# A change to a kernel

A Trainium2 kernel in raw Bass. Each change is traced through the code before it is run; then its result is given, and at the end why.

## The inputs

From the reference program:

~~~python
D_MODEL = 1024
BATCH = 1
SEQ = 128
DEPTH = 2
DEC_BATCH = 1
DEC_SEQ = 256
PAST_LEN = 128
GRID_W = 64
N_Q_HEADS = 8
N_KV_HEADS = 2
GQA_GROUP = N_Q_HEADS // N_KV_HEADS
HEAD_DIM = 64
AXIS_DIM = HEAD_DIM // 2
ATTN_WIDTH = N_Q_HEADS * HEAD_DIM
KV_WIDTH = N_KV_HEADS * HEAD_DIM
ROPE_THETA = 10000.0
Q_BLOCK = 128
HGRN_HEADS = 4
HGRN_K = 128
HGRN_V = 128
HGRN_WIDTH = HGRN_HEADS * HGRN_K
HGRN_CHUNK = 64
N_EXPERTS = 16
N_GROUPS = 4
EXPERTS_PER_GROUP = N_EXPERTS // N_GROUPS
TOP_K = 2
D_FF = 512
EPS = 1e-6
IN_WIDTHS = (ATTN_WIDTH, KV_WIDTH, KV_WIDTH, HGRN_WIDTH, HGRN_WIDTH, HGRN_WIDTH, HGRN_WIDTH, HGRN_WIDTH, D_MODEL, D_MODEL)
IN_COLS = ATTN_WIDTH + 2 * KV_WIDTH + 5 * HGRN_WIDTH + 2 * D_MODEL
kernel_name = 'hybrid_gqa_hgrn2_moe_diffusion_step'
F32 = jnp.float32
_drawn_inputs = setup_inputs
def setup_inputs(seed: int = 0) -> dict:
    key = jax.random.key(seed)
    ks = jax.random.split(key, 32)
    def nrm(k, shape, scale=1.0):
        return jax.random.normal(k, shape, F32) * scale
    return {
        'x_prompt': nrm(ks[0], (BATCH, SEQ, D_MODEL)),
        'x_sample': nrm(ks[1], (DEC_BATCH, DEC_SEQ, D_MODEL)),
        'cache_k': nrm(ks[2], (DEC_BATCH, DEPTH, N_KV_HEADS, PAST_LEN, HEAD_DIM)),
        'cache_v': nrm(ks[3], (DEC_BATCH, DEPTH, N_KV_HEADS, PAST_LEN, HEAD_DIM)),
        'state_fwd': nrm(ks[4], (DEC_BATCH, DEPTH, HGRN_HEADS, HGRN_K, HGRN_V), 0.5),
        'state_bwd': nrm(ks[5], (DEC_BATCH, DEPTH, HGRN_HEADS, HGRN_K, HGRN_V), 0.5),
        'c': nrm(ks[6], (DEC_BATCH, D_MODEL)),
        'c_ctx': nrm(ks[7], (D_MODEL,)),
        'norm1_w': 1.0 + nrm(ks[8], (DEPTH, D_MODEL), 0.02),
        'norm2_w': 1.0 + nrm(ks[9], (DEPTH, D_MODEL), 0.02),
        'w_mod': nrm(ks[10], (DEPTH, D_MODEL, 6 * D_MODEL), 0.5 * D_MODEL ** -0.5),
        'b_mod': nrm(ks[11], (DEPTH, 6 * D_MODEL), 0.02),
        'w_in': nrm(ks[12], (DEPTH, D_MODEL, IN_COLS), D_MODEL ** -0.5),
        'q_norm_w': 1.0 + nrm(ks[13], (DEPTH, HEAD_DIM), 0.02),
        'k_norm_w': 1.0 + nrm(ks[14], (DEPTH, HEAD_DIM), 0.02),
        'hgrn_lb_fwd': 1.0 + nrm(ks[15], (DEPTH, HGRN_WIDTH), 0.1),
        'hgrn_lb_bwd': 1.0 + nrm(ks[16], (DEPTH, HGRN_WIDTH), 0.1),
        'hgrn_norm_w': 1.0 + nrm(ks[17], (DEPTH, HGRN_V), 0.02),
        'w_br_attn': nrm(ks[18], (DEPTH, ATTN_WIDTH, D_MODEL), ATTN_WIDTH ** -0.5),
        'w_br_hgrn': nrm(ks[19], (DEPTH, HGRN_WIDTH, D_MODEL), HGRN_WIDTH ** -0.5),
        'w_out': nrm(ks[20], (DEPTH, D_MODEL, D_MODEL), D_MODEL ** -0.5),
        'w_router': nrm(ks[21], (D_MODEL, N_EXPERTS), D_MODEL ** -0.5),
        'b_router': nrm(ks[22], (N_EXPERTS,), 0.01),
        'w_exp_gate': nrm(ks[23], (DEPTH, N_EXPERTS, D_MODEL, D_FF), D_MODEL ** -0.5),
        'w_exp_up': nrm(ks[24], (DEPTH, N_EXPERTS, D_MODEL, D_FF), D_MODEL ** -0.5),
        'w_exp_down': nrm(ks[25], (DEPTH, N_EXPERTS, D_FF, D_MODEL), D_FF ** -0.5),
    }
def setup_inputs(seed=0):
    import zlib
    import numpy as np
    out = dict(_drawn_inputs(seed))
    spreads = {}
    factors = {'cache_k': 3.142,
     'state_fwd': 8.0,
     'state_bwd': 8.0,
     'norm1_w': 2.798,
     'q_norm_w': 8.0,
     'k_norm_w': 2.86,
     'hgrn_norm_w': 4.239}
    for name, (base, spread) in spreads.items():
        noise = np.random.default_rng([zlib.crc32(name.encode()), seed]).standard_normal(out[name].shape)
        drawn = base * np.exp(spread * noise) if base else spread * noise
        out[name] = __import__('jax').numpy.asarray(drawn.astype(out[name].dtype))
    for name, factor in factors.items():
        out[name] = (out[name] * factor).astype(out[name].dtype)
    return out
~~~

## The kernel

This version passes the check below. Parts that the changes do not touch are left out, as marked.

~~~python
from contextlib import ExitStack
import numpy as np
import concourse.bass as bass
from concourse import mybir
F32 = mybir.dt.float32
I32 = mybir.dt.int32
U8 = mybir.dt.uint8
ALU = mybir.AluOpType
ACT = mybir.ActivationFunctionType
AX = mybir.AxisListType
P = 128
D = 1024
KC = D // P
NT = 3
TOK = NT * P
DEPTH = 2
NQ, NKV, HD = 8, 2, 64
HH, HK = 4, 128
SEG = HH * NT
NE, NG, EPG = 16, 4, 4
FF = 512
BLK = 64
EPS = 1e-6
# ... lines 24 to 30 left out
MODS = 12
# ... lines 32 to 37 stand in the diff
    for kind in ("q", "kv", "hq", "ff", "fb", "i", "g"):
        units.append((kind, 0))
        if L == 0 and kind in MOD_BEHIND:
            units += [("mod", MOD_BEHIND[kind] + i) for i in range(2)]
# ... lines 42 to 56 left out
COL0 = {("q", 0): 0, ("kv", 0): 512, ("hq", 0): 768, ("ff", 0): 1280, ("fb", 0): 1792, ("i", 0): 2304,
        ("g", 0): 2816, ("ga", 0): 3328, ("ga", 1): 3840, ("gh", 0): 4352, ("gh", 1): 4864}
# ... lines 59 to 73 stand in the diff
GROUP_NO = {lg: n for n, lg in enumerate(ALL_GROUPS)}
# ... lines 75 to 91 left out
LEV_STEPS = NLEV + 1
# ... lines 93 to 98 left out
C_ID, C_TRI, C_ONE, C_IOTA, C_E64, C_OB, C_BEFORE, C_COS, C_SIN, C_SEL = 0, 128, 256, 384, 448, 464, 480, 496, 624, 752
# ... lines 100 to 109 left out
    for cnd in range(2):
# ... lines 111 to 120 left out
    masks = np.zeros((P, LEV_STEPS, P), np.uint8)
# ... lines 122 to 127 left out
def build(nc, a, o):
# ... lines 129 to 132 left out
    with ExitStack() as ctx:
        def sb(name, shape, dt=F32):
            return ctx.enter_context(nc.sbuf_tensor(name, shape, dt))
        def sem(name):
            return ctx.enter_context(nc.semaphore(name))
        ring = sb("ring", [P, 6, 4096])
        xs = sb("xs", [P, NT, D])
        rows_nw = sb("rows_nw", [P, (NT + 1) * D])
        hT_gen = sb("hT_gen", [P, KC * TOK + 9240])
        modb = sb("modb", [P, 3, 2, D])
        hrow = rows_nw[:, 0:NT * D].rearrange("p (t c) -> p t c", t=NT)
        nw = rows_nw[:, NT * D:(NT + 1) * D]
        hT = hT_gen[:, 0:KC * TOK].rearrange("p (k t) -> p k t", k=KC)
# ... lines 146 to 152 stand in the diff
        qnw = sb("qnw", [P, DEPTH, HD])
        knw = sb("knw", [P, DEPTH, HD])
        hnw = sb("hnw", [P, DEPTH, HK])
        cst = sb("cst", [P, KC, 2, 16])
        brow = sb("brow", [P, DEPTH, P])
        wr = sb("wr", [P, KC, NE])
        br = sb("br", [P, NE])
        stat = sb("stat", [P, 96])
# ... lines 161 to 164 left out
        wgt = sb("wgt", [P, 2, NT])
# ... lines 166 to 180 left out
        E = [S[:, 3072:4608], S[:, 4608:6144]]
# ... lines 182 to 199 left out
        gs = E[0][:, 0:768].rearrange("p (b t) -> p b t", b=2)
# ... lines 201 to 226 left out
        results = gen[:, 0:2 * NT * D].rearrange("p (t c d) -> p t c d", t=NT, c=2)
# ... lines 228 to 231 left out
        bank = [pG[0][:, :], pG[1][:, :], pS[:, 0, :], pS[:, 1, :]] + [x[:, :] for x in pX]
        landed = [sem(f"landed{s}") for s in range(9)]
        setup_in = sem("setup_in")
        prow_silu = sem("prow_silu")
        prow_T = sem("prow_T")
        cst_ready = sem("cst_ready")
        lb_ready = sem("lb_ready")
        small_in = sem("small_in")
        x_in = sem("x_in")
        zeroed = sem("zeroed")
        layer_in = sem("layer_in")
        nw_in = sem("nw_in")
        ctx_in = sem("ctx_in")
# ... lines 245 to 252 stand in the diff
        ms_done = sem("ms_done")
        rstd_done = sem("rstd_done")
        h_ready = sem("h_ready")
        hT_made = sem("hT_made")
        hT_v = sem("hT_v")
        hT_a = sem("hT_a")
        group = sem("group")
# ... lines 260 to 328 left out
        e_gate = sem("e_gate")
# ... lines 330 to 342 left out
        yg_in = [sem(f"yg_in{t}") for t in range(NT)]
        x_done = sem("x_done")
# ... lines 345 to 356 left out
        def gno(L, name):
# ... lines 358 to 364 stand in the diff
            "ff": lambda L, i: (f_sig, 2 * HH * L + i + 1),
# ... lines 366 to 370 left out
            "gh": lambda L, i: (gh_ready, KC * L + i + 1),
            "wbh": lambda L, i: (wbh_done, KC * L + i + 1),
            "wo": lambda L, i: (wo_evac, 2 * NT * L + i + 1),
# ... lines 374 to 381 stand in the diff
        def _(sp):
            sp.dma_start(prow[0:8, :], a["c_ctx"].rearrange("(k c) -> k c", k=8)).then_inc(setup_in, 16)
            sp.dma_start(prow[8:16, :], a["c"].rearrange("b (k c) -> (b k) c", k=8)).then_inc(setup_in, 16)
# ... lines 385 to 390 stand in the diff
            def unit(L, name):
                s = UNIT_SLOT[L][UNIT_NO[L][name]]
                kind, i = name
                dst = ring[:, s, :].rearrange("p (k n) -> p k n", k=KC)
                if kind == "mod":
                    c0 = 512 * (i % MODS)
                    src = a["w_mod"][i // MODS].rearrange("(k p) n -> p k n", p=P)[:, :, c0:c0 + 512]
                elif kind == "wba" or kind == "wbh":
                    dst = ring[:, s, :].rearrange("p (k n) -> p k n", k=4)
                    src = a["w_br_attn" if kind == "wba" else "w_br_hgrn"][L].rearrange("(k p) n -> p k n", p=P)
                elif kind == "wo":
                    src = a["w_out"][L].rearrange("(k p) n -> p k n", p=P)[:, :, 512 * i:512 * (i + 1)]
                else:
                    width = 256 if kind == "kv" else 512
                    c0 = COL0[name]
                    dst = dst[:, :, 0:width]
                    src = a["w_in"][L].rearrange("(k p) n -> p k n", p=P)[:, :, c0:c0 + width]
                sp.dma_start(dst, src).then_inc(landed[s], 16)
# ... lines 409 to 421 left out
            for L in range(DEPTH):
# ... lines 423 to 465 left out
                def behind(p, c0, c):
# ... lines 467 to 470 left out
                    sp.wait_ge(e_up, p * 2 + (L * NE + c0 + 1))
                    expert(L, e, s0, 1)
                    sp.wait_ge(e_down, p * 2 + (L * NE + c0 + 1))
                    sp.wait_ge(v_pe, sp.snap(ov) * 4 + V0)
# ... lines 475 to 482 left out
            sp.wait_ge(x_done, NT * (DEPTH - 1) + 1)
            sp.dma_start(y_prompt[0], xs[:, 0, :]).then_inc(out_done, 16)
            for t in range(1, NT):
                sp.wait_ge(x_done, NT * (DEPTH - 1) + t + 1)
                sp.dma_start(y_sample[0, (t - 1) * P:t * P, :], xs[:, t, :]).then_inc(out_done, 16)
            sp.wait_ge(out_done, 16 * NT)
            sp.wait_ge(st_stored, 16 * 2 * DEPTH)
            sp.wait_ge(kv_stored, 16 * 2 * DEPTH)
        @block.gpsimd
        def _(pool):
            own = [0]
            def link(ins):
# ... lines 495 to 503 stand in the diff
                    pool.dma_start(modb[:, dst, cnd, :], src.broadcast_to([P, D])).then_inc(s, 16)
            def mean_root(s, n, stat0, width, done):
                pool.wait_ge(s, n)
                return pool.tensor_tensor(stat[:, stat0:stat0 + width], stat[:, stat0:stat0 + width],
                                          half[:, 0:width], ALU.pow).then_inc(done, 1)
# ... lines 509 to 527 stand in the diff
                    pool.dma_start(Kd[:, 3, :, u, :], ck).then_inc(ctx_in, 16)
                pool.dma_start(Vt[:, 3, :].rearrange("p (g d) -> p g d", g=NKV),
# ... lines 530 to 536 stand in the diff
                    r0 = 16 + 8 * n
                    mean_root(qk_ms, 2 * NT * L + n + 1, r0, heads, pool_own)
# ... lines 539 to 583 left out
                for t in range(NT):
                    pool.wait_ge(sg_mul, NT * L + t + 1)
                    s4 = sg[:, t, :].rearrange("p (h v) -> p h v", h=HH)
                    pool.tensor_tensor(s4, s4, bc(hnw[:, L, :], [P, HH, HK], 1), ALU.mult).then_inc(sg_ready, 1)
# ... lines 588 to 594 stand in the diff
                pool.wait_ge(st_ready, 4 * (L + 1))
# ... lines 596 to 602 stand in the diff
                pool.wait_ge(route_ready, L + 1)
                for t in range(NT):
                    for c in range(2):
                        pool.indirect_dma_start(x_scr[:, :], bass.IndirectOffsetOnAxis(ap=idx[:, c, t:t + 1], axis=0),
                                                hrow[:, t, :], None).then_inc(x_put, 16)
# ... lines 608 to 615 left out
                with pool.Fori(1, NLOAD // 2) as p:
# ... lines 617 to 627 stand in the diff
                        pool.indirect_dma_start(results[:, t, c, :], None, y_scr[:, :],
                                                bass.IndirectOffsetOnAxis(ap=idx[:, c, t:t + 1], axis=0)
                                                ).then_inc(yg_in[t], 16)
        @block.scalar
        def _(act):
            def sync_group(L, name):
                act.wait_ge(group, gno(L, name) + 1)
                return bank[gno(L, name) % 2]
# ... lines 636 to 660 stand in the diff
            def mods_behind(L, kind):
                if L == 0 and kind in MOD_BEHIND:
# ... lines 663 to 665 left out
                    mod_store(L, m)
                    mod_store(L, m + 1)
            def hT_half(n, t):
# ... lines 669 to 685 stand in the diff
                    act.activation(hrow[:, t, :], xs[:, t, :], ACT.Square,
                                   accum_out=stat[:, t:t + 1]).then_inc(sq_done, 1)
# ... lines 688 to 690 left out
            def att(L, k):
                if k < ATT_STEPS:
                    nk = P if k % NT == 0 else 3 * P
                    c0 = 80 + 8 * (k % 2)
# ... lines 695 to 697 left out
                    for u in range(2):
                        act.activation(prob[:, k % 2, u, 0:nk], bank[2 + u][:, 0:nk], ACT.Exp,
                                       bias=stat[:, c0 + 2 + u:c0 + 3 + u], scale=float(HD) ** -0.5,
                                       accum_out=stat[:, c0 + 4 + u:c0 + 5 + u]).then_inc(at_exp, 1)
# ... lines 702 to 707 left out
            def lev(L, s):
                if s < LEV_STEPS:
                    for side in range(2):
                        act.wait_ge(lv_D, 2 * (NLEV * L + s - 1) + side + 1)
                        x = LR[s % 2][side]
# ... lines 713 to 721 stand in the diff
                                   ACT.Sigmoid).then_inc(sig_done, 1)
# ... lines 723 to 759 left out
                for j in range(KC):
# ... lines 761 to 771 stand in the diff
                    ins = act.activation(dec[:, d, :], Cs[d][:, :, 128], ACT.Exp)
# ... lines 773 to 780 left out
                for d in range(2):
                    dst = (new_sf, new_sb)[d][0, L].rearrange("h k v -> k h v")
                    act.dma_start(dst, St_out[:, d, :, :]).then_inc(st_stored, 16)
                for t in range(NT):
                    act.wait_ge(o_mm, NT * L + t + 1)
                    act.activation(E[0][:, t * 512:(t + 1) * 512], bank[O_BANK[t]], ACT.Square).then_inc(o_sq, 1)
# ... lines 787 to 790 left out
                for j in range(KC):
# ... lines 792 to 794 left out
                    act.activation(gs[:, j % 2, :], ps[:, 0:TOK], ACT.Sigmoid).then_inc(gh_ready, 1)
# ... lines 796 to 840 left out
                    act.wait_ge(e_ydma[j], 32 * (NE // 2) * (L + 1) + Y0)
# ... lines 842 to 847 stand in the diff
            def link(ins):
                own[0] += 1
                ins.then_inc(dve_own, 1)
                dve.wait_ge(dve_own, own[0])
            def sync_group(L, name):
                dve.wait_ge(group, gno(L, name) + 1)
                return bank[gno(L, name) % 2]
# ... lines 855 to 861 left out
            dve.wait_ge(prow_T, 1)
# ... lines 863 to 868 stand in the diff
            link(dve.tensor_tensor(lb4[:, 0], lr[:, 0], lr[:, 1], ALU.max))
            for l in range(DEPTH):
# ... lines 871 to 877 left out
            link(dve.tensor_tensor(lbe[:, 0, :], lbe[:, 1, :], lbe[:, 2, :], ALU.add))
            dve.tensor_tensor(lbT[:, 0].rearrange("p d h -> p (d h)"), lbe[:, 1, :], lbe[:, 1, :], ALU.subtract)
# ... lines 880 to 888 stand in the diff
                link(ins)
            def hT_half(n, t):
# ... lines 891 to 912 stand in the diff
                link(dve.scalar_tensor_tensor(h, x, stat[:, t:t + 1], scale, ALU.mult, ALU.mult))
                dve.tensor_tensor(h, h, shift, ALU.add).then_inc(h_ready, 1)
            def att(L, k):
                if k < ATT_STEPS:
                    nk = P if k % NT == 0 else 3 * P
                    c0 = 80 + 8 * (k % 2)
# ... lines 919 to 963 left out
            def wba(L, j):
# ... lines 965 to 967 left out
            def fin(L, i, dst, src):
                dve.wait_ge(fin_E, 4 * L + i + 1)
                dve.tensor_tensor(dst, dst, src, ALU.mult).then_inc(fin_W, 1)
            def kd_evac(L, i):
# ... lines 972 to 995 stand in the diff
                    isq, t = n < NT, n % NT
                    heads = NQ if isq else NKV
                    ps = sync_group(L, ("q" if isq else "kv", t))
# ... lines 999 to 1006 left out
                    ms = stat[:, 16 + 8 * n:16 + 8 * n + heads]
                    link(dve.tensor_reduce(ms, sq, AX.X, ALU.add))
                    dve.tensor_scalar(ms, ms, 1.0 / HD, EPS, ALU.mult, ALU.add).then_inc(qk_ms, 1)
# ... lines 1010 to 1023 left out
                for d, kind in enumerate(("ff", "fb")):
                    for h in range(HH):
                        dve.wait_ge(f_sig, 2 * HH * L + HH * d + h + 1)
                        x = kg[d][:, h * TOK:(h + 1) * TOK]
                        dve.tensor_scalar(x, x, omT[:, L, d, h:h + 1], lbT[:, L, d, h:h + 1], ALU.mult,
                                          ALU.add).then_inc(f_done, 1)
# ... lines 1030 to 1034 left out
                    dve.tensor_scalar(kg[d], kg[d], -1.0, 1.0, ALU.mult, ALU.add).then_inc(C_ready, 1)
# ... lines 1036 to 1042 left out
                        att(L, ATT_AT[("g", t)])
# ... lines 1044 to 1049 stand in the diff
                for i in range(4):
                    kd_evac(L, i)
                wba(L, 1)
# ... lines 1053 to 1066 left out
                for t in range(NT):
# ... lines 1068 to 1071 left out
                    dve.tensor_scalar(ms, ms, 1.0 / HK, EPS, ALU.mult, ALU.add).then_inc(o_ms, 1)
# ... lines 1073 to 1083 left out
                for j in range(KC):
                    ps = sync_group(L, ("wbh", j))
                    dve.wait_ge(gh_ready, KC * L + j + 1)
# ... lines 1087 to 1093 stand in the diff
                    ps = sync_group(L, ("wo", n))
                    dve.tensor_tensor(wo_tmp[:, n % 2, :], ps, modb[:, 2, min(t, 1), 512 * i:512 * (i + 1)],
# ... lines 1096 to 1098 left out
                    dve.tensor_tensor(x, x, wo_tmp[:, n % 2, :], ALU.add).then_inc(x_mid, 1)
# ... lines 1100 to 1210 left out
                with dve.Fori(0, 6) as p:
# ... lines 1212 to 1227 stand in the diff
                return pe.transpose(out, in_, ident[0:n, 0:n])
            def unit_in(L, name):
                s, n = landed_n(L, name)
                pe.wait_ge(landed[s], n)
                if name[0] in ("wba", "wbh"):
                    return ring[:, s, :].rearrange("p (k n) -> p k n", k=4)
                return ring[:, s, :].rearrange("p (k n) -> p k n", k=KC)
# ... lines 1235 to 1238 left out
            def start_group(L, name):
                n = gno(L, name)
                if n >= 2:
                    bank_read(n - 2)
                return bank[n % 2]
            def finish_group(ins):
                ins.then_inc(group, 1)
            def mod(L, m):
                w = unit_in(L, ("mod", m))
                ps = start_group(L, ("mod", m))
                if m == 0:
                    pe.wait_ge(layer_in, 16 * DEPTH)
# ... lines 1251 to 1259 left out
            def mod_sum(L, m):
                ps = start_group(L, ("ms", m))
                pe.wait_ge(mod_evac, m + 1)
                r = 32 * (m % 2)
                finish_group(pe.matmul(ps[r:r + 32, :], const[:, C_SEL:C_SEL + 32], mod_parts(m),
                                       start=True, stop=True))
            def mods_behind(L, kind):
                if L == 0 and kind in MOD_BEHIND:
                    m = MOD_BEHIND[kind]
                    mod(L, m)
# ... lines 1270 to 1284 stand in the diff
                    ins = pe.matmul(ps[:, 0:width], hT[:, k, t * P:(t + 1) * P], w[:, k, 0:width],
                                    start=(k == 0), stop=(k == KC - 1))
                finish_group(ins)
# ... lines 1288 to 1292 left out
            def norm_turn(n, t):
                pe.wait_ge(h_ready, NT * n + t + 1)
                for hf in range(2):
                    for c in range(4):
                        k = 4 * hf + c
                        ins = transpose(bank[2 + 2 * t + hf][:, P * c:P * (c + 1)], hrow[:, t, P * k:P * (k + 1)])
                    ins.then_inc(hT_made, 1)
            def logits(L, t):
                pe.wait_ge(hT_v, NT * (2 * L + 1) + t + 1)
                pe.wait_ge(hT_a, NT * (2 * L + 1) + t + 1)
# ... lines 1303 to 1383 left out
            def turn(dst, src, n, c0=0):
                for c in range(c0, n):
                    ins = transpose(dst[:, P * c:P * (c + 1)], src[:, P * c:P * (c + 1)])
                return ins
# ... lines 1388 to 1396 stand in the diff
                    pe.wait_ge(e_y, NE * L + 1)
# ... lines 1398 to 1412 stand in the diff
                    rows(L, ("kv", t), w, 256, t)
                w = unit_in(L, ("hq", 0))
# ... lines 1415 to 1445 left out
                for j in range(KC):
                    if j % 4 == 0:
                        w = unit_in(L, ("ga", j // 4))
# ... lines 1449 to 1458 stand in the diff
                    if j == 1:
# ... lines 1460 to 1599 left out
    consts, masks = shape_constants()
# ... lines 1601 to 1606 left out
~~~

## The check

Each version is built for the chip and then run in the instruction-level simulator with its race detector on. The run must end, and the outputs must be finite and agree with the reference within bounds. A version can fail by a data race, a semaphore race, a deadlock, NaN or inf, wrong values, a read of memory that it has not written, or a refusal by the build. The simulator fills memory that was never written with NaN and refuses most reads of bytes that still belong to an earlier tile.

## Change 1, to the kernel above

~~~diff
--- before.py
+++ after.py
@@ -32,6 +32,8 @@
 MOD_FIRST = 4
 MOD_BEHIND = {"hq": 4, "fb": 6}
 MOD_LEV = 8
+COL_MODS = [0, 1, 2, 3, 12, 13, 14, 15]
+ROW_MODS = [m for m in range(DEPTH * MODS) if m not in COL_MODS]
 def mix_units(L):
     lev = [("mod", MOD_LEV * (L + 1) + j) for j in range(KC)]
     units = [("mod", m) for m in range(MOD_FIRST)] if L == 0 else []
@@ -59,15 +61,17 @@
 def mod_groups(first, last):
     return [(kind, m + i) for m in range(first, last, 2) for kind in ("mod", "ms") for i in range(2)]
 def groups(L):
-    gs = [("mod", m) for m in range(MOD_FIRST)] if L == 0 else []
+    def after(m):
+        return ("mc" if m in COL_MODS else "ms", m)
+    gs = [g for m in range(MOD_FIRST) for g in (("mod", m), after(m))] if L == 0 else []
     for kind in ("q", "kv", "hq", "ff", "fb", "i", "g"):
         gs += [(kind, i) for i in range(HH if kind in ("hq", "ff", "fb") else NT)]
         if L == 0 and kind in MOD_BEHIND:
             gs += mod_groups(MOD_BEHIND[kind], MOD_BEHIND[kind] + 2)
     for j in range(KC):
         m = MOD_LEV * (L + 1) + j
-        gs += [("ga", j)] + [("ms", m - 1)] * (j > 0) + [("mod", m)]
-    return (gs + [("ms", m)] + [("wba", j) for j in range(KC)] + [(k, j) for j in range(KC) for k in ("gh", "wbh")]
+        gs += [("ga", j)] + [after(m - 1)] * (j > 0) + [("mod", m)]
+    return (gs + [after(m)] + [("wba", j) for j in range(KC)] + [(k, j) for j in range(KC) for k in ("gh", "wbh")]
             + [("wo", n) for n in range(2 * NT)])
 GROUPS = [groups(L) for L in range(DEPTH)]
 ALL_GROUPS = [(L, g) for L in range(DEPTH) for g in GROUPS[L]]
@@ -146,7 +150,9 @@
         gen = hT_gen[:, KC * TOK:KC * TOK + 9240]
         const = sb("const", [P, NCONST])
         masks = sb("masks", [P, LEV_STEPS, P], U8)
-        prow = sb("prow", [32, P])
+        prow = sb("prow", [48, P])
+        nwT = sb("nwT", [P, DEPTH, KC])
+        modT = sb("modT", [P, DEPTH, 2, KC, 2])
         lbT = sb("lbT", [P, DEPTH, 2, HH])
         omT = sb("omT", [P, DEPTH, 2, HH])
         lbe = sb("lbe", [P, 4, 8])
@@ -245,8 +251,8 @@
         mod_stored = [sem("mod_stored0"), sem("mod_stored1")]
         mod_evac = sem("mod_evac")
         ms_evac = sem("ms_evac")
-        mod_bc = sem("mod_bc")
-        mod_bcv = sem("mod_bcv")
+        mc_evac = sem("mc_evac")
+        y_scaled = sem("y_scaled")
         mods_in = sem("mods_in")
         gate_in = sem("gate_in")
         sq_done = sem("sq_done")
@@ -358,7 +364,8 @@
             return GROUP_NO[L, name]
         EVAC = {
             "mod": lambda L, i: (mod_evac, i + 1),
-            "ms": lambda L, i: (ms_evac, i - MOD_FIRST + 1),
+            "ms": lambda L, i: (ms_evac, ROW_MODS.index(i) + 1),
+            "mc": lambda L, i: (mc_evac, COL_MODS.index(i) + 1),
             "q": lambda L, i: (qkv_evac, 2 * NT * L + i + 1),
             "kv": lambda L, i: (qkv_evac, 2 * NT * L + NT + i + 1),
             "hq": lambda L, i: (hgq_ready, HH * L + i + 1),
@@ -374,8 +381,8 @@
         }
         def mod_parts(m):
             return modb[:, 2, 0, 512 * (m % 2):512 * (m % 2 + 1)]
-        def mods_stored(m):
-            return 32 * (m - MOD_FIRST) // 2
+        def mods_stored(m, parity):
+            return 32 * len([i for i in ROW_MODS if i < m and i % 2 == parity])
         def bc(ap, shape, axis):
             return ap.unsqueeze(axis).broadcast_to(shape)
         @block.sync
@@ -385,6 +392,7 @@
             for d, n in enumerate(("hgrn_lb_fwd", "hgrn_lb_bwd")):
                 sp.dma_start(prow[16 + 8 * d:24 + 8 * d, :],
                              a[n].rearrange("l (h c) -> (l h) c", h=HH)).then_inc(setup_in, 16)
+            sp.dma_start(prow[32:48, :], a["norm1_w"].rearrange("l (k c) -> (l k) c", k=KC)).then_inc(setup_in, 16)
             sp.dma_start(const[:, :], a["consts"]).then_inc(setup_in, 16)
             ov = sp.alloc_register("sp_further")
             sp.reg_mov(ov, 0)
@@ -495,9 +503,8 @@
                 own[0] += 1
                 ins.then_inc(pool_own, 1)
                 pool.wait_ge(pool_own, own[0])
-            def load_norm(L, which):
-                src = a[("norm1_w", "norm2_w")[which]][L:L + 1, :]
-                pool.dma_start(nw[:, :], src.broadcast_to([P, D])).then_inc(nw_in, 16)
+            def load_norm(L):
+                pool.dma_start(nw[:, :], a["norm2_w"][L:L + 1, :].broadcast_to([P, D])).then_inc(nw_in, 16)
             def load_mod(L, v, dst, s):
                 for cnd in range(2):
                     src = mod_scr[L, cnd:cnd + 1, v * D:(v + 1) * D]
@@ -509,19 +516,17 @@
             pool.wait_ge(zeroed, 1)
             for L in range(DEPTH):
                 pool.dma_start(brow[0:6 * D // P, L, :], a["b_mod"][L].rearrange("(r c) -> r c", c=P)).then_inc(layer_in, 16)
-            pool.wait_ge(landed[0], 16)
-            load_norm(0, 0)
-            pool.dma_start(xs[:, 0, :], a["x_prompt"][0]).then_inc(x_in, 16)
-            pool.dma_start(xs[:, 1:3, :], a["x_sample"][0].rearrange("(t p) c -> p t c", p=P)).then_inc(x_in, 16)
-            pool.wait_ge(landed[3], 16)
-            for n, (dst, name, w) in enumerate(((qnw, "q_norm_w", HD), (knw, "k_norm_w", HD), (hnw, "hgrn_norm_w", HK))):
-                for L in range(DEPTH):
-                    pool.dma_start(dst[:, L, :], a[name][L:L + 1, :].broadcast_to([P, w])).then_inc(small_in, 16)
-            pool.dma_start(wr[:, :, :], a["w_router"].rearrange("(p k) e -> p k e", p=P)).then_inc(small_in, 16)
-            pool.dma_start(br[:, :], a["b_router"].rearrange("(a e) -> a e", a=1).broadcast_to([P, NE])).then_inc(small_in, 16)
-            pool.dma_start(masks[:, :, :].rearrange("p s t -> p (s t)"), a["masks"]).then_inc(small_in, 16)
             for L in range(DEPTH):
-                mean_root(ms_done, (NT + 1) * L + 1, 0, NT, rstd_done)
+                for t in range(NT):
+                    mean_root(ms_done, 2 * NT * L + t + 1, t, 1, rstd_done)
+                if L == 0:
+                    pool.wait_ge(landed[3], 16)
+                for n, (dst, name, w) in enumerate(((qnw, "q_norm_w", HD), (knw, "k_norm_w", HD), (hnw, "hgrn_norm_w", HK))):
+                    for L in range(DEPTH):
+                        pool.dma_start(dst[:, L, :], a[name][L:L + 1, :].broadcast_to([P, w])).then_inc(small_in, 16)
+                pool.dma_start(wr[:, :, :], a["w_router"].rearrange("(p k) e -> p k e", p=P)).then_inc(small_in, 16)
+                pool.dma_start(br[:, :], a["b_router"].rearrange("(a e) -> a e", a=1).broadcast_to([P, NE])).then_inc(small_in, 16)
+                pool.dma_start(masks[:, :, :].rearrange("p s t -> p (s t)"), a["masks"]).then_inc(small_in, 16)
                 pool.wait_ge(h_ready, 2 * NT * L + NT)
                 ck = a["cache_k"][0, L].rearrange("g k d -> k g d")
                 for u in range(2):
@@ -530,7 +535,7 @@
                                a["cache_v"][0, L].rearrange("g k d -> k g d")).then_inc(ctx_in, 16)
                 for d, n in enumerate(("state_fwd", "state_bwd")):
                     pool.dma_start(St[:, d, :, :], a[n][0, L].rearrange("h k v -> k h v")).then_inc(ctx_in, 16)
-                load_norm(L, 1)
+                load_norm(L)
                 for n in range(2 * NT):
                     isq, t = n < NT, n % NT
                     heads = NQ if isq else NKV
@@ -588,7 +593,7 @@
                 for t in range(NT):
                     mean_root(o_ms, NT * L + t + 1, 64 + 4 * t, HH, o_rstd)
                 for b in range(2):
-                    pool.wait_ge(mod_stored[b], mods_stored(MOD_LEV * (L + 2)))
+                    pool.wait_ge(mod_stored[b], mods_stored(MOD_LEV * (L + 2), b))
                 load_mod(L, 2, 2, gate_in)
                 pool.wait_ge(group, gno(L, ("wba", KC - 1)) + 1)
                 pool.wait_ge(o_mm, NT * (L + 1))
@@ -596,7 +601,7 @@
                 load_mod(L, 3, 0, mods_in)
                 load_mod(L, 4, 1, mods_in)
                 for t in range(NT):
-                    mean_root(ms_done, (NT + 1) * L + t + 2, t, 1, rstd_done)
+                    mean_root(ms_done, NT * (2 * L + 1) + t + 1, t, 1, rstd_done)
                 pool.wait_ge(x_mid, 2 * NT * (L + 1))
                 load_mod(L, 5, 2, gate_in)
                 pool.wait_ge(x_zero, X0)
@@ -617,11 +622,6 @@
                     for j in range(2):
                         pool.wait_ge(e_xTp, p * 2 + (NLOAD * L + j - 1))
                         load_rows(p * (2 * BLK) + (2 + j) * BLK, xrow[j], x_got[j])
-                if L + 1 < DEPTH:
-                    pool.wait_ge(e_gate, NE * L + 4)
-                    load_norm(L + 1, 0)
-                    load_mod(L + 1, 0, 0, mods_in)
-                    load_mod(L + 1, 1, 1, mods_in)
                 pool.wait_ge(y_all, L + 1)
                 for t in range(NT):
                     for c in range(2):
@@ -636,25 +636,28 @@
             act.sem_inc(e_silu, 1)
             act.sem_inc(e_y, 1)
             act.sem_inc(xo_got, 1)
-            act.wait_ge(setup_in, 16 * 5)
+            act.wait_ge(setup_in, 16 * 6)
             act.activation(prow[0:16, :], prow[0:16, :], ACT.Silu).then_inc(prow_silu, 1)
             act.wait_ge(lb_ready, 1)
             act.activation(lbe[:, 1:3, :], lbe[:, 1:3, :], ACT.Exp).then_inc(lb_ready, 1)
+            act.wait_ge(landed[0], 16)
+            act.dma_start(xs[:, 0, :], a["x_prompt"][0]).then_inc(x_in, 16)
+            act.dma_start(xs[:, 1:3, :], a["x_sample"][0].rearrange("(t p) c -> p t c", p=P)).then_inc(x_in, 16)
             further = act.alloc_register("act_further")
             further_l = act.alloc_register("act_further_layer")
             act.reg_mov(further, 0)
             def mod_copy(L, m):
                 ps = sync_group(L, ("mod", m))
-                if 2 <= m < MOD_FIRST + 2:
-                    act.wait_ge(mod_bc, min(m - 1, MOD_FIRST))
-                elif MOD_FIRST + 2 <= m:
-                    act.wait_ge(mod_stored[m % 2], mods_stored(m - m % 2))
+                if m - 2 in COL_MODS:
+                    act.wait_ge(group, gno(0, ("mc", m - 2)) + 1)
+                elif m >= 2:
+                    act.wait_ge(mod_stored[m % 2], mods_stored(m, m % 2))
                 act.copy(mod_parts(m), ps).then_inc(mod_evac, 1)
             def mod_store(L, m):
                 ps = sync_group(L, ("ms", m))
                 r = 32 * (m % 2)
                 act.copy(mod_parts(m)[r:r + 32, :], ps[r:r + 32, :]).then_inc(ms_evac, 1)
-                act.wait_ge(ms_evac, m - MOD_FIRST + 1)
+                act.wait_ge(ms_evac, ROW_MODS.index(m) + 1)
                 for cnd in range(2):
                     dst = mod_scr[m // MODS, cnd:cnd + 1, 512 * (m % MODS):512 * (m % MODS + 1)]
                     act.dma_start(dst, mod_parts(m)[r + 16 * cnd:r + 16 * cnd + 1, :]).then_inc(mod_stored[m % 2], 16)
@@ -669,17 +672,26 @@
                 act.wait_ge(hT_made, 2 * NT * n + 2 * t + 2)
                 act.copy(hT[:, 4:8, t * P:(t + 1) * P],
                          bank[3 + 2 * t].rearrange("p (k t) -> p k t", k=4)).then_inc(hT_a, 1)
-            def norm1(L):
-                for t in range(NT):
-                    squares = gen[:, D * (2 * NT + t):D * (2 * NT + t + 1)]
-                    if L == 0:
-                        act.wait_ge(x_in, 32)
-                    else:
-                        act.wait_ge(x_done, NT * (L - 1) + t + 1)
-                    act.activation(squares, xs[:, t, :], ACT.Square,
-                                   accum_out=stat[:, t:t + 1]).then_inc(sq_done, 1)
-                for t in range(NT):
-                    hT_half(2 * L, t)
+            def scale_y(L, t):
+                act.wait_ge(yg_in[t], 32 * (L + 1))
+                y0 = results[:, t, 0, :]
+                act.activation(y0, y0, ACT.Identity, scale=wgt[:, 0, t:t + 1]).then_inc(y_scaled, 1)
+            def norm1_square(L, t):
+                if L == 0:
+                    act.wait_ge(x_in, 32)
+                else:
+                    act.wait_ge(x_done, NT * (L - 1) + t + 1)
+                act.activation(gen[:, D * (2 * NT + t):D * (2 * NT + t + 1)], xs[:, t, :], ACT.Square,
+                               accum_out=stat[:, t:t + 1]).then_inc(sq_done, 1)
+            def norm1_out(L, t):
+                cnd = min(t, 1)
+                act.wait_ge(hT_made, 2 * NT * 2 * L + 2 * t + 2)
+                act.wait_ge(mc_evac, MOD_FIRST * (L + 1))
+                for k in range(4, KC):
+                    ins = act.activation(hT[:, k, t * P:(t + 1) * P], bank[3 + 2 * t][:, P * (k - 4):P * (k - 3)],
+                                         ACT.Identity, bias=modT[:, L, 0, k, cnd:cnd + 1],
+                                         scale=modT[:, L, 1, k, cnd:cnd + 1])
+                ins.then_inc(hT_a, 1)
             def norm2(L):
                 for t in range(NT):
                     act.wait_ge(x_mid, 2 * NT * L + 2 * t + 2)
@@ -713,9 +725,19 @@
                         act.activation(x, x, ACT.Exp).then_inc(lv_E, 1)
             for L in range(DEPTH):
                 if L == 0:
-                    for m in range(MOD_FIRST):
+                    for m in range(2):
                         mod_copy(L, m)
-                norm1(L)
+                    for t in range(NT):
+                        norm1_square(L, t)
+                    for m in range(2, MOD_FIRST):
+                        mod_copy(L, m)
+                else:
+                    norm1_square(L, 0)
+                    scale_y(L - 1, 2)
+                    norm1_square(L, 1)
+                    norm1_square(L, 2)
+                for t in range(NT):
+                    norm1_out(L, t)
                 for h in range(HH - 1):
                     sync_group(L, ("hq", h))
                     act.activation(qh[:, h * TOK:(h + 1) * TOK], bank[gno(L, ("hq", h)) % 2][:, 0:TOK],
@@ -761,11 +783,12 @@
                     ps = sync_group(L, ("ga", j))
                     act.activation(mergedT[:, j, :], ps[:, 0:TOK], ACT.Sigmoid).then_inc(ga_ready, 1)
                     m = MOD_LEV * (L + 1) + j
-                    if j > 0:
+                    if j > 0 and m - 1 in ROW_MODS:
                         mod_store(L, m - 1)
                     lev(L, j + 1)
                     mod_copy(L, m)
-                mod_store(L, m)
+                if m in ROW_MODS:
+                    mod_store(L, m)
                 act.wait_ge(lv_mm, LEV_TILES * L + NT * (LEV_STEPS - 1))
                 act.activation(E[1].rearrange("p (s t) -> p s t", s=SEG), Cs[1][:, :, 0:128], ACT.Exp)
                 for d in range(2):
@@ -842,6 +865,8 @@
                 act.wait_ge(v_dma, act.snap(further) * 32 + Y0)
                 act.wait_ge(xo_got, act.snap(further) * 32 + 1)
                 act.sem_inc(y_all, 1)
+                for t in range(2 if L + 1 < DEPTH else NT):
+                    scale_y(L, t)
         @block.vector
         def _(dve):
             own = [0]
@@ -863,6 +888,7 @@
             for cnd in range(2):
                 ins = dve.tensor_copy(cst[:, :, cnd, :], bc(bank[2][:, 8 * cnd:8 * cnd + 8], [P, KC, 16], 2))
             ins.then_inc(cst_ready, 1)
+            dve.tensor_copy(nwT[:, :, :].rearrange("p l k -> p (l k)"), bank[2][:, 32:48])
             link(dve.tensor_copy(lraw[:, :], bank[2][:, 16:32]))
             lr = lraw[:, :].rearrange("p (d l h) -> p l d h", d=2, l=DEPTH)
             lb4 = lbe[:, :, :].rearrange("p n (d h) -> p n d h", d=2)
@@ -880,9 +906,9 @@
             link(dve.tensor_tensor(lbT[:, 1].rearrange("p d h -> p (d h)"), lbe[:, 0, :], lbe[:, 1, :], ALU.subtract))
             link(dve.tensor_scalar(omT[:, :, :, :].rearrange("p l d h -> p (l d h)"),
                                    lbT[:, :, :, :].rearrange("p l d h -> p (l d h)"), -1.0, 1.0, ALU.mult, ALU.add))
-            def norm_scale(n):
-                dve.wait_ge(mods_in, 16 * 4 * n)
-                dve.wait_ge(nw_in, 16 * (n + 1))
+            def norm_scale(L):
+                dve.wait_ge(mods_in, 16 * 4 * (L + 1))
+                dve.wait_ge(nw_in, 16 * (L + 1))
                 for cnd in range(2):
                     ins = dve.scalar_tensor_tensor(modb[:, 1, cnd, :], modb[:, 1, cnd, :], 1.0, nw[:, :],
                                                    ALU.add, ALU.mult)
@@ -891,22 +917,46 @@
                 dve.wait_ge(hT_made, 2 * NT * n + 2 * t + 1)
                 dve.tensor_copy(hT[:, 0:4, t * P:(t + 1) * P],
                                 bank[2 + 2 * t].rearrange("p (k t) -> p k t", k=4)).then_inc(hT_v, 1)
-            def norm1(L):
-                dve.wait_ge(sq_done, NT * (2 * L + 1))
-                dve.tensor_scalar(stat[:, 0:NT], stat[:, 0:NT], 1.0 / D, EPS, ALU.mult, ALU.add).then_inc(ms_done, 1)
-                dve.wait_ge(rstd_done, (NT + 1) * L + 1)
-                for t in range(NT):
-                    cnd = min(t, 1)
-                    link(dve.scalar_tensor_tensor(hrow[:, t, :], xs[:, t, :], stat[:, t:t + 1], modb[:, 1, cnd, :],
-                                                  ALU.mult, ALU.mult))
-                    dve.tensor_tensor(hrow[:, t, :], hrow[:, t, :], modb[:, 0, cnd, :], ALU.add).then_inc(h_ready, 1)
-                for t in range(NT):
-                    hT_half(2 * L, t)
+            def mod_cols(m):
+                l, v, k0 = m // MODS, m % MODS // 2, 4 * (m % 2)
+                ps = sync_group(0, ("mc", m))[:, 0:8].rearrange("p (k c) -> p k c", c=2)
+                dst = modT[:, l, v, k0:k0 + 4, :]
+                if v == 0:
+                    ins = dve.tensor_copy(dst, ps)
+                else:
+                    ins = dve.scalar_tensor_tensor(dst, ps, 1.0, bc(nwT[:, l, k0:k0 + 4], [P, 4, 2], 2),
+                                                   ALU.add, ALU.mult)
+                ins.then_inc(mc_evac, 1)
+            def norm1_mean(L, t):
+                dve.wait_ge(sq_done, NT * 2 * L + t + 1)
+                dve.tensor_scalar(stat[:, t:t + 1], stat[:, t:t + 1], 1.0 / D, EPS, ALU.mult,
+                                  ALU.add).then_inc(ms_done, 1)
+            def norm1_rows(L, t):
+                dve.wait_ge(rstd_done, 2 * NT * L + t + 1)
+                dve.tensor_scalar(hrow[:, t, :], xs[:, t, :], stat[:, t:t + 1], None, ALU.mult).then_inc(h_ready, 1)
+            def norm1_out(L, t):
+                cnd = min(t, 1)
+                dve.wait_ge(hT_made, 2 * NT * 2 * L + 2 * t + 1)
+                for k in range(4):
+                    ins = dve.tensor_scalar(hT[:, k, t * P:(t + 1) * P],
+                                            bank[2 + 2 * t][:, P * k:P * (k + 1)],
+                                            modT[:, L, 1, k, cnd:cnd + 1], modT[:, L, 0, k, cnd:cnd + 1],
+                                            ALU.mult, ALU.add)
+                ins.then_inc(hT_v, 1)
+            def combine(L, t, part):
+                y0, y1 = results[:, t, 0, :], results[:, t, 1, :]
+                if part == 0:
+                    dve.wait_ge(yg_in[t], 32 * (L + 1))
+                    dve.wait_ge(y_scaled, NT * L + t + 1)
+                    link(dve.scalar_tensor_tensor(y0, y1, wgt[:, 1, t:t + 1], y0, ALU.mult, ALU.add))
+                    link(dve.tensor_tensor(y0, y0, modb[:, 2, min(t, 1), :], ALU.mult))
+                else:
+                    dve.tensor_tensor(xs[:, t, :], xs[:, t, :], y0, ALU.add).then_inc(x_done, 1)
             def norm2(L, t):
                 dve.wait_ge(sq_done, NT * (2 * L + 1) + t + 1)
                 dve.tensor_scalar(stat[:, t:t + 1], stat[:, t:t + 1], 1.0 / D, EPS, ALU.mult,
                                   ALU.add).then_inc(ms_done, 1)
-                dve.wait_ge(rstd_done, (NT + 1) * L + t + 2)
+                dve.wait_ge(rstd_done, NT * (2 * L + 1) + t + 1)
                 h = hrow[:, t, :].rearrange("p (k c) -> p c k", k=KC)
                 x, scale, shift = (v.rearrange("p (c k) -> p c k", k=KC)
                                    for v in (xs[:, t, :], modb[:, 1, min(t, 1), :], modb[:, 0, min(t, 1), :]))
@@ -972,24 +1022,40 @@
                 dve.wait_ge(kd_T, 4 * L + i + 1)
                 dve.wait_ge(fin_E, 4 * L + 3 + i // 2)
                 dve.tensor_copy(kdT[i // 2][:, i % 2, :], bank[2 + i]).then_inc(kd_Tv, 1)
-            dve.wait_ge(nw_in, 16)
-            for m in range(MOD_FIRST):
-                dve.wait_ge(mod_bc, m + 1)
-                cut = slice(512 * (m % 2), 512 * (m % 2 + 1))
-                for cnd in range(2):
-                    ps, dst = bank[2 + 2 * (m % 3) + cnd], modb[:, m // 2, cnd, cut]
-                    if m < 2:
-                        ins = dve.tensor_copy(dst, ps)
-                    else:
-                        ins = dve.scalar_tensor_tensor(dst, ps, 1.0, nw[:, cut], ALU.add, ALU.mult)
-                ins.then_inc(mod_bcv, 1)
-            dve.wait_ge(mod_bcv, MOD_FIRST)
             further = dve.alloc_register("dve_further")
             dve.reg_mov(further, 0)
             for L in range(DEPTH):
-                norm1(L)
                 if L == 0:
+                    for m in range(2):
+                        mod_cols(m)
+                    for t in range(NT):
+                        norm1_mean(L, t)
+                    for t in range(NT):
+                        norm1_rows(L, t)
+                    mod_cols(2)
+                    dve.wait_ge(mc_evac, 3)
+                    for t in range(NT):
+                        norm1_out(L, t)
+                    mod_cols(3)
                     dve.wait_ge(small_in, SMALL_LOADS)
+                else:
+                    dve.wait_ge(gate_in, 16 * 4 * L)
+                    combine(L - 1, 0, 0)
+                    combine(L - 1, 0, 1)
+                    combine(L - 1, 1, 0)
+                    norm1_mean(L, 0)
+                    combine(L - 1, 1, 1)
+                    norm1_rows(L, 0)
+                    combine(L - 1, 2, 0)
+                    norm1_mean(L, 1)
+                    dve.wait_ge(mc_evac, MOD_FIRST * (L + 1))
+                    norm1_out(L, 0)
+                    combine(L - 1, 2, 1)
+                    norm1_rows(L, 1)
+                    norm1_mean(L, 2)
+                    norm1_out(L, 1)
+                    norm1_rows(L, 2)
+                    norm1_out(L, 2)
                 for d in range(2):
                     dve.memset(Cs[d][:, :, 0:1], 0.0)
                 for n in range(2 * NT):
@@ -1044,6 +1110,9 @@
                 dve.wait_ge(kv_stored, 16 * 2 * (L + 1))
                 for s in range(LEV_STEPS + 2):
                     lev(L, s)
+                    m = MOD_LEV * (L + 1) + s - 1
+                    if s > 0 and m < MOD_LEV * (L + 2) and m in COL_MODS:
+                        mod_cols(m)
                 fin(L, 0, E[1], kg[1])
                 fin(L, 1, E[0], kg[0])
                 wba(L, 0)
@@ -1087,7 +1156,7 @@
                     dve.tensor_tensor(gs[:, j % 2, :], ps[:, 0:TOK], gs[:, j % 2, :], ALU.mult).then_inc(wbh_done, 1)
                     dve.wait_ge(wbh_done, KC * L + j + 1)
                     dve.tensor_tensor(mergedS[:, j, :], mergedT[:, j, :], gs[:, j % 2, :], ALU.add).then_inc(merged, 1)
-                norm_scale(2 * L + 1)
+                norm_scale(L)
                 dve.wait_ge(gate_in, 16 * (4 * L + 2))
                 for n in range(2 * NT):
                     i, t = n % 2, n // 2
@@ -1212,16 +1281,10 @@
                     expert_of(p, 3)
                     expert_of(p, 4)
                 expert_of(6, 3, False)
-                if L + 1 < DEPTH:
-                    norm_scale(2 * (L + 1))
-                dve.wait_ge(gate_in, 16 * (4 * L + 4))
-                for t in range(NT):
-                    dve.wait_ge(yg_in[t], 32 * (L + 1))
-                    y0, y1 = results[:, t, 0, :], results[:, t, 1, :]
-                    link(dve.tensor_scalar(y0, y0, wgt[:, 0, t:t + 1], None, ALU.mult))
-                    link(dve.scalar_tensor_tensor(y0, y1, wgt[:, 1, t:t + 1], y0, ALU.mult, ALU.add))
-                    link(dve.tensor_tensor(y0, y0, modb[:, 2, min(t, 1), :], ALU.mult))
-                    dve.tensor_tensor(xs[:, t, :], xs[:, t, :], y0, ALU.add).then_inc(x_done, 1)
+            dve.wait_ge(gate_in, 16 * 4 * DEPTH)
+            for t in range(NT):
+                combine(DEPTH - 1, t, 0)
+                combine(DEPTH - 1, t, 1)
         @block.tensor
         def _(pe):
             def transpose(out, in_, n=P):
@@ -1270,15 +1333,13 @@
                     mod(L, m + 1)
                     mod_sum(L, m)
                     mod_sum(L, m + 1)
-            def mod_broadcast(m):
+            def mod_cols(L, m):
+                ps = start_group(L, ("mc", m))
                 pe.wait_ge(mod_evac, m + 1)
-                if m >= 3:
-                    pe.wait_ge(mod_bcv, m - 2)
-                for cnd in range(2):
-                    c0 = C_SEL + 16 * cnd
-                    ins = pe.matmul(bank[2 + 2 * (m % 3) + cnd], const[:, c0:c0 + 1].broadcast_to([P, P]),
-                                    mod_parts(m), start=True, stop=True)
-                ins.then_inc(mod_bc, 1)
+                for c in range(4):
+                    ins = pe.matmul(ps[:, 2 * c:2 * c + 2], mod_parts(m)[:, P * c:P * (c + 1)],
+                                    const[:, C_SEL:C_SEL + 32:16], start=True, stop=True)
+                finish_group(ins)
             def rows(L, name, w, width, t):
                 ps = start_group(L, name)
                 for k in range(KC):
@@ -1388,9 +1449,9 @@
             further = pe.alloc_register("pe_further")
             pe.reg_mov(further, 0)
             pe.sem_inc(v_pe, V0)
-            pe.wait_ge(setup_in, 16 * 5)
+            pe.wait_ge(setup_in, 16 * 6)
             pe.wait_ge(prow_silu, 1)
-            transpose(bank[2][:, 0:32], prow[:, :], 32).then_inc(prow_T, 1)
+            transpose(bank[2][:, 0:48], prow[:, :], 48).then_inc(prow_T, 1)
             pe.wait_ge(cst_ready, 1)
             for L in range(DEPTH):
                 if L > 0:
@@ -1398,15 +1459,18 @@
                 else:
                     for m in range(MOD_FIRST):
                         mod(L, m)
-                        if m > 0:
-                            mod_broadcast(m - 1)
-                    mod_broadcast(MOD_FIRST - 1)
-                for t in range(NT):
-                    norm_turn(2 * L, t)
-                pe.wait_ge(hT_v, NT * (2 * L + 1))
-                pe.wait_ge(hT_a, NT * (2 * L + 1))
-                w = unit_in(L, ("q", 0))
-                for t in range(NT):
+                        if m == 2:
+                            for t in range(NT):
+                                norm_turn(2 * L, t)
+                        mod_cols(L, m)
+                w = None
+                for t in range(NT):
+                    if L > 0:
+                        norm_turn(2 * L, t)
+                    pe.wait_ge(hT_v, NT * 2 * L + t + 1)
+                    pe.wait_ge(hT_a, NT * 2 * L + t + 1)
+                    if w is None:
+                        w = unit_in(L, ("q", 0))
                     rows(L, ("q", t), w, 512, t)
                 w = unit_in(L, ("kv", 0))
                 for t in range(NT):
@@ -1449,10 +1513,10 @@
                     cols(L, ("ga", j), w, P * (j % 4), hT, KC)
                     m = MOD_LEV * (L + 1) + j
                     if j > 0:
-                        mod_sum(L, m - 1)
+                        (mod_cols if m - 1 in COL_MODS else mod_sum)(L, m - 1)
                     lev(L, j)
                     mod(L, m)
-                mod_sum(L, m)
+                (mod_cols if m in COL_MODS else mod_sum)(L, m)
                 w = unit_in(L, ("wba", 0))
                 for j in range(KC):
                     cols(L, ("wba", j), w, P * j, attnT, 4)
~~~

### Trace

1. The hunks, in order.
 - `COL_MODS`/`ROW_MODS` and `groups`: mod chunks 0-3 and 12-15 get a group `("mc", m)` instead of a broadcast or `("ms", m)`. Banks 0 and 1.
 - Buffers: `prow` grows to 48 rows; new `nwT` and `modT`. Semaphores: `mod_bc` and `mod_bcv` go, `mc_evac` and `y_scaled` come.
 - `EVAC`, `mods_stored`: counts by list index and parity.
 - Sync: one more `setup_in` load, `prow[32:48]`.
 - Pool: `load_norm(L)` loads only `norm2_w`; the x loads leave for the scalar queue; small loads move inside `for L in range(DEPTH)`; one `mean_root` per tile; layer-1 `load_mod` calls removed.
 - Scalar: `setup_in` 96, x loads, `mod_copy`, `scale_y`, `norm1_square`, `norm1_out` (banks 3, 5, 7).
 - Vector: `nwT` copy, `mod_cols`, `norm1_*`, `combine`, `norm_scale(L)`.
 - Tensor: `mod_cols`, the 48-row transpose, `norm_turn` interleaved with q rows.

2. Setup. Loads on `setup_in`: c_ctx, c, two hgrn, norm1_w, const = 6, and both `act.wait_ge(setup_in, 16 * 6)` and `pe.wait_ge(setup_in, 16 * 6)` take all six. `transpose(bank[2][:, 0:48], prow[:, :], 48)` has a 48-partition input, `ident[0:48, 0:48]` and a [128, 48] output, all legal. Columns 32:48 hold `norm1_w` as (l k), and `nwT` is filled in that order. The write of `nwT` has no link, but later linked Vector instructions stand between it and its reader in `mod_cols(2)`. This closes.

3. Opening mod groups. `GROUPS[0]` starts mod0, mc0, mod1, mc1, mod2, mc2, mod3, mc3, numbers 0 to 7. The tensor loop issues mod(m), then mod_cols(m), the same order. Group 2 waits on `mod_evac` 1 and group 3 on `mc_evac` 1. Is `mod_parts(2)` overwritten while mc0 still reads it? `mod_copy` waits `group >= gno(0, ("mc", 0)) + 1 = 2`, so mc0 is complete. mod_copy(3) waits for mc1, `group >= 4`. Closed.

4. Operands of the mc matmul. The stationary operand is `mod_parts(m)[:, P*c:P*(c+1)]`, [128,128] in SBUF; the moving operand is `const[:, C_SEL:C_SEL + 32:16]`, columns C_SEL and C_SEL+16, shape [128, 2]; the output is [128, 2] fp32 in one bank. Four matmuls with `start=True` in one bank each clear the bank's has_written bits, but none accumulates, so no data are lost, as the Trainium skill's PSUM page has it (only bits are cleared). The evacuation view `[:, 0:8]` as (k c) matches columns 2c, 2c+1.

5. `modT` indices. m=0,1 give v=0, k0=0,4; m=2,3 give v=1. For m=12..15, l=1 and the same v. `norm1_out` on Vector uses k=0..3, written by m=0 and m=2; its `dve.wait_ge(mc_evac, 3)` covers both. The scalar half uses k=4..7 after `mc_evac >= 4`. The values agree: rows scaled by rstd, transposed, then times nw(1+scale) plus shift.

6. Does the layer-0 start close a cycle among tensor, vector and scalar? Vector needs mc0 and mc1, which tensor issues first. Scalar copies mod0 and mod1, then squares xs after `x_in >= 32`; its own loads wait on `landed[0]`. Vector means give `ms_done` 1, 2, 3; Pool's first loop with L=0 waits 1, 2, 3 and gives `rstd_done` 1, 2, 3. Vector rows give `h_ready` 1, 2, 3. Tensor, after mod(2), turns the three tiles into banks 2-7. Bank 2 was last read by the setup copies, which precede `h_ready` on Vector. mc2 is group 5 and needs mc1 evacuated; mod3 is group 6 and needs `mod_evac` 3, from scalar's copy after its squares. No cycle here; `h_ready` stands at 3.

7. Pool, first trip of the outer loop, traced as Python. After the three `mean_root` calls comes `if L == 0: pool.wait_ge(landed[3], 16)`. The next statement is at the level of that `if`:
 `for n, (dst, name, w) in enumerate(...):` with, inside, `for L in range(DEPTH):` and `pool.dma_start(dst[:, L, :], ...)`.
 Both loops use the name `L`. Before the change the inner one ran in a loop outside the layer loop, so the layer loop set L afterwards. Is L still 0 afterwards? Python gives a `for` no scope of its own: after three passes over 0, 1, L is 1. Nothing printed sets it back before the next statements.

8. The next wait in that first trip is `pool.wait_ge(h_ready, 2 * NT * L + NT)` = 2·3·1 + 3 = 9 in place of 3. Who raises `h_ready` to 9? Layer-0 norm1 rows: 3. Layer-0 `norm2`: three more, 6. Layer-1 `norm1_rows(1, t)`: 7, 8, 9. So Pool waits for the end of layer 1's norm1.

9. Can Vector reach layer 1 without Pool? `norm2(0, t)` has `dve.wait_ge(rstd_done, NT * (2 * L + 1) + t + 1)` = 4 for t=0. `rstd_done` is incremented only by Pool's `mean_root` with that semaphore: three times before the blocked wait, and the fourth stands behind it. Layer-1 `norm1_rows` comes after norm2 on Vector's stream. Hence Pool waits on Vector for h_ready 9, and Vector waits on Pool for rstd_done 4, for ever.

10. The block is probably met earlier still: the q/k mean roots, `mean_root(qk_ms, 2 * NT * L + n + 1, ...)`, also stand behind the wait. The lines consuming them are left out, but step 9 needs none of them. The context loads on `ctx_in` are behind it too.

11. Does something else fail before the queue stops? The small loads run once before the block: 3·2 + 3 = 9 DMAs, what Vector's `SMALL_LOADS` wait needs if its unprinted value still counts one set. The second set, in the next outer trip, would rewrite `qnw`, `masks` and `wr` during use, but Pool never gets there. Likewise `cache_k[0, L]` with the wrong L would be wrong data, never issued.

12. Other places, briefly. `mods_stored(16, b)`: ROW_MODS below 16 of one parity are 4 (4,6,8,10 or 5,7,9,11), giving 128, equal to 4 chunks of two DMAs at 16. Layer 0's `ga` trips use m=8..15, with 12..15 going to mc and `mod_cols(m)` on Vector at s=5..8. `ms_done` for norm2 starts at `NT*(2L+1)+1` = 4, matching the three norm1 increments. New bytes per partition, `nwT` 64 and `modT` 256, are small; the full total cannot be formed. `scalar.activation` with `Identity` and [P,1] bias and scale from `modT` is a legal form.

13. Weighing. The opening sequence closes in steps 2 to 6. The shadowed `L` makes a wait of 9 that no schedule can satisfy, since the engine meant to raise it needs Pool's fourth `rstd_done`. The duplicate small loads and wrong-layer cache reads lie behind that wait. The forecast is a hang in layer 0, with Pool on `h_ready`.

Verdict before the run: it deadlocks (chance of passing: 2 in 100).

### Result

The version deadlocked.

~~~text
DeadlockException: Deadlock detected!
simulate(): machine quiescent with 34 timeline(s) still parked — deadlock:
  core 0 I-1217: parked on SemWait { wait: SyncWait { sync_type: semaphore, id: 143, ant_name: Some("qk_T"), wait_mode: sem_ge_imm, wait_value: Some(5), wait_reg: None }, receive_overhead_ns: 8 }
  core 0 I-2961: parked on SemWait { wait: SyncWait { sync_type: semaphore, id: 143, ant_name: Some("qk_T"), wait_mode: sem_ge_imm, wait_value: Some(1), wait_reg: None }, receive_overhead_ns: 7 }
  core 0 I-5251: parked on SemWait { wait: SyncWait { sync_type: semaphore, id: 142, ant_name: Some("qk_ready"), wait_mode: sem_ge_imm, wait_value: Some(1), wait_reg: None }, receive_overhead_ns: 29 }
[cut]
~~~

## Trying a fix

Steps 7 to 10 found this fault. The cut message, with 34 timelines parked, prints waits for `qk_T` 5 and 1 and `qk_ready` 1, likely starved behind Pool. The repair must keep the layer's `L` and issue the small loads once, without their second set.

~~~diff
--- before.py
+++ after.py
@@ -522,10 +522,10 @@
                 if L == 0:
                     pool.wait_ge(landed[3], 16)
-                for n, (dst, name, w) in enumerate(((qnw, "q_norm_w", HD), (knw, "k_norm_w", HD), (hnw, "hgrn_norm_w", HK))):
-                    for L in range(DEPTH):
-                        pool.dma_start(dst[:, L, :], a[name][L:L + 1, :].broadcast_to([P, w])).then_inc(small_in, 16)
-                pool.dma_start(wr[:, :, :], a["w_router"].rearrange("(p k) e -> p k e", p=P)).then_inc(small_in, 16)
-                pool.dma_start(br[:, :], a["b_router"].rearrange("(a e) -> a e", a=1).broadcast_to([P, NE])).then_inc(small_in, 16)
-                pool.dma_start(masks[:, :, :].rearrange("p s t -> p (s t)"), a["masks"]).then_inc(small_in, 16)
+                    for dst, name, w in ((qnw, "q_norm_w", HD), (knw, "k_norm_w", HD), (hnw, "hgrn_norm_w", HK)):
+                        for l in range(DEPTH):
+                            pool.dma_start(dst[:, l, :], a[name][l:l + 1, :].broadcast_to([P, w])).then_inc(small_in, 16)
+                    pool.dma_start(wr[:, :, :], a["w_router"].rearrange("(p k) e -> p k e", p=P)).then_inc(small_in, 16)
+                    pool.dma_start(br[:, :], a["b_router"].rearrange("(a e) -> a e", a=1).broadcast_to([P, NE])).then_inc(small_in, 16)
+                    pool.dma_start(masks[:, :, :].rearrange("p s t -> p (s t)"), a["masks"]).then_inc(small_in, 16)
                 pool.wait_ge(h_ready, 2 * NT * L + NT)
                 ck = a["cache_k"][0, L].rearrange("g k d -> k g d")
~~~

In the first trip `L` stays 0, so Pool waits for `h_ready` 3, which the three norm1 rows supply, and then serves `qk_ms` and the fourth `rstd_done`. Nine small loads are issued once, as before the change. No bytes or new waits are added. What remains open is what the hang hid: the interleaved layer-1 norm, the reuse of `modb` and `gen`, and left-out lines. The printed counts for these agree, which favours a pass. Chance of passing: 80 in 100.

The patched version passed the check.

The run passed. It confirms in the simulator that the renamed variable and the single set of small loads let Pool go on; it did not test the rename and the indent apart, and the patched version was not run on a chip. The patch cures the fault, adds no wait and gives up nothing of the change. That the parked `qk_T` and `qk_ready` waits starve behind Pool is a guess at left-out lines, marked "likely".

## Why change 1 failed

The deciding rule is Python's: a `for` opens no scope, and its variable keeps the last value after the loop. Every later wait value in that trip that names `L` is computed from that value while the program is built. Before change 1 the same shadowing loop stood ahead of the layer loop, which then set `L` itself, so nothing read the leftover value. The wait is built into the program, so a chip would hang too (not run).

The trace in hindsight. Step 7 decided it, by asking what `L` holds after the inner loop; steps 8 and 9 carried it to the wait that cannot be met. Step 10 rested partly on left-out lines and said "probably". Step 11 made its finding depend on the unprinted `SMALL_LOADS` still counting one set, 3·2 + 3 = 9 loads. The pass of the patched version, which issues one set, shows in the simulator that 9 loads satisfy that wait. The second set of loads and the wrong-layer cache reads named there are absent from the patched version. Its pass also bears out, in the simulator, the opening order of steps 3 to 6.

To carry over. When a block with its own loop is moved inside another loop, compare the loop variables' names. Then recompute each later wait value and index with the value that the inner loop leaves behind.
